# A change to a kernel

A Trainium2 kernel in raw Bass. Each change is traced through the code before it is run; then its result is given, and at the end why.

## The inputs

From the reference program:

~~~python
D_MODEL = 1024
BATCH = 1
SEQ = 512
DEPTH = 1
MEM_LEN = 256
CONV_WIDTH = 512
CONV_K = 3
HG_HEADS = 4
HG_F = 128
HG_I = 128
HG_QK = HG_HEADS * HG_F
HG_WIDTH = HG_HEADS * HG_I
HG_CHUNK = 32
MEM_HEADS = 4
MEM_HEAD_DIM = 128
MEM_WIDTH = MEM_HEADS * MEM_HEAD_DIM
N_BRANCH = 3
BRANCH_WIDTH = 512
D_FF = 4 * D_MODEL
ALPHA = (2.0 * DEPTH) ** 0.25
BETA = (8.0 * DEPTH) ** -0.25
LN_EPS = 1e-5
RMS_EPS = 1e-6
IN_SPLITS = (CONV_WIDTH, CONV_WIDTH, CONV_WIDTH, HG_QK, HG_QK, HG_WIDTH, HG_WIDTH, MEM_WIDTH, D_MODEL, D_MODEL, D_MODEL)
IN_COLS = sum(IN_SPLITS)
kernel_name = "hybrid_conv_hgrn2_memattn_postnorm"
_drawn_inputs = setup_inputs
def setup_inputs(seed: int = 0) -> dict:
    key = jax.random.key(seed)
    ks = jax.random.split(key, 20)
    nrm = jax.random.normal
    f32 = jnp.float32
    return {
        'x': nrm(ks[0], (BATCH, SEQ, D_MODEL), f32),
        'mem': nrm(ks[1], (BATCH, MEM_LEN, D_MODEL), f32),
        'lower_bounds': 0.02 * nrm(ks[2], (DEPTH, HG_QK), f32),
        'w_in': nrm(ks[3], (DEPTH, D_MODEL, IN_COLS), f32) * D_MODEL ** -0.5,
        'conv_w': nrm(ks[4], (DEPTH, CONV_K, CONV_WIDTH), f32) * CONV_K ** -0.5,
        'hg_norm_w': 1.0 + 0.02 * nrm(ks[5], (DEPTH, HG_I), f32),
        'w_mem_k': nrm(ks[6], (DEPTH, D_MODEL, MEM_WIDTH), f32) * D_MODEL ** -0.5,
        'w_mem_v': nrm(ks[7], (DEPTH, D_MODEL, MEM_WIDTH), f32) * (D_MODEL ** -0.5 * BETA),
        'w_branch': nrm(ks[8], (DEPTH, N_BRANCH, BRANCH_WIDTH, D_MODEL), f32) * (BRANCH_WIDTH ** -0.5 * BETA),
        'b_gate': 0.02 * nrm(ks[9], (DEPTH, N_BRANCH * D_MODEL), f32),
        'w_o': nrm(ks[10], (DEPTH, D_MODEL, D_MODEL), f32) * (D_MODEL ** -0.5 * BETA),
        'ln1_g': 1.0 + 0.02 * nrm(ks[11], (DEPTH, D_MODEL), f32),
        'ln1_b': 0.02 * nrm(ks[12], (DEPTH, D_MODEL), f32),
        'w_up': nrm(ks[13], (DEPTH, D_MODEL, D_FF), f32) * (D_MODEL ** -0.5 * BETA),
        'w_down': nrm(ks[14], (DEPTH, D_FF, D_MODEL), f32) * (D_FF ** -0.5 * BETA),
        'ln2_g': 1.0 + 0.02 * nrm(ks[15], (DEPTH, D_MODEL), f32),
        'ln2_b': 0.02 * nrm(ks[16], (DEPTH, D_MODEL), f32),
    }
def setup_inputs(seed=0):
    import zlib
    import numpy as np
    out = dict(_drawn_inputs(seed))
    spreads = {}
    factors = {'mem': 6.068,
     'hg_norm_w': 64.0,
     'w_mem_k': 6.932,
     'w_mem_v': 5.81,
     'b_gate': 8.0,
     'ln1_g': 7.595,
     'ln1_b': 7.854,
     'ln2_g': 8.165,
     'ln2_b': 8.173}
    for name, (base, spread) in spreads.items():
        noise = np.random.default_rng([zlib.crc32(name.encode()), seed]).standard_normal(out[name].shape)
        drawn = base * np.exp(spread * noise) if base else spread * noise
        out[name] = __import__('jax').numpy.asarray(drawn.astype(out[name].dtype))
    for name, factor in factors.items():
        out[name] = (out[name] * factor).astype(out[name].dtype)
    return out
~~~

## The kernel

This version passes the check below. Parts that the changes do not touch are left out, as marked.

~~~python
from contextlib import ExitStack
import concourse.bass as bass
from concourse import mybir
F32 = mybir.dt.float32
F32R = mybir.dt.float32r
U32 = mybir.dt.uint32
ALU = mybir.AluOpType
ACT = mybir.ActivationFunctionType
AX_X = mybir.AxisListType.X
P = 128
T = 512
D = 1024
KD = D // P
M = 256
WID = 512
HEADS = WID // P
TB = T // P
C = 32
NCH = T // C
QD = P // C
DFF = 4 * D
DEPTH = 1
ALPHA = (2.0 * DEPTH) ** 0.25
LN_EPS = 1e-5
RMS_EPS = 1e-6
SCALE = float(P) ** -0.5
SLAB = 2048
MAIN = 4
COL = dict(cb=0, cc=WID, ch=2 * WID, q=3 * WID, f=4 * WID, v=5 * WID, g=6 * WID, mq=7 * WID, gate=8 * WID)
PROJ = ["mq", "f", "q", "v", "g", "cc", "ch", "cb"]
S_PROJ, N_PROJ = 4, len(PROJ)
S_GATE, N_GATE = S_PROJ + 2 * N_PROJ, 6
S_OUT = S_GATE + 3 * N_GATE
S_MLP, N_MLP = S_OUT + 4, 11
G_MLP = DFF // D
M_PROJ, M_GATE = 8, 8 + 2 * 16
M_OUT = M_GATE + 3 * 16
M_MLP = M_OUT + 8
AUX_PRO = [("t%d" % i, 4 + i % 4) for i in range(13)]
AUX_HALF = ([("as%d" % b, 4 + b) for b in range(4)] + [("pt%d" % b, 4 + b) for b in range(4)]
            + [("pv0", 4), ("pv1", 5), ("sc0", 4), ("sc1", 5), ("ko0", 6), ("ko1", 7), ("kv0", 6), ("kv1", 7)]
            + [("out0", 4), ("out1", 5), ("ms0", 6), ("ms1", 7)])
AUX_LN = [("x%d%d" % (b, j), 4 + 2 * (b % 2) + j) for b in range(TB) for j in range(2)]
PRODUCTS = ("m1", "m5", "m6", "m3", "m2", "m7", "m4")
FORM_OF = dict(m1=0, m2=1, m5=2, m7=3, m6=4, m3=5, m4=0)
FORMS = 6
UP_SLABS = 4
PAIRS = 4
DOWN_BANK = dict(m1=4, m6=4, m7=4, m4=4, m5=6, m3=6, m2=0)
DOWN_OPENS = ("m1", "m5", "m2")
LAST_READ = dict(m6="m1", m7="m6", m4="m7", m3="m5")
SHARED = ((2, 0), (2, 1), (3, 0), (0, 0))
LAST_BLOCKS = (2, 3, 0)
LAST_FOUR = (("m7", 0), ("m4", 0), ("m7", 1), ("m4", 1))
def made(g, name, r):
    at = 2 * PRODUCTS.index(name) + r
    if g == G_MLP - 1 and (name, r) in LAST_FOUR:
        at = 2 * len(PRODUCTS) - 4 + LAST_FOUR.index((name, r))
    return 2 * len(PRODUCTS) * g + at + 1
def down_bank(g, name):
    return 2 if g == G_MLP - 1 and name == "m4" else DOWN_BANK[name]
def down_slab(g, name):
    return S_MLP + g * N_MLP + UP_SLABS + PRODUCTS.index(name)
def uses(bank, seq):
    return sum(1 for _, b in seq if b == bank)
class Aux:
    def __init__(self, seq, before):
        self.seq = seq
        self.index = {n: i for i, (n, _) in enumerate(seq)}
        self.bank = dict(seq)
        self.first = sum(len(s) * r for s, r in before)
        self.before = {b: sum(uses(b, s) * r for s, r in before) for b in range(4, 8)}
    def done(self, name, it=0):
        return it * len(self.seq) + (self.first + self.index[name] + 1)
    def earlier(self, name, it=0):
        b = self.bank[name]
        return it * uses(b, self.seq) + (self.before[b] + uses(b, self.seq[:self.index[name]]))
    def read(self, name, it=0):
        return self.earlier(name, it) + 1
PRO = Aux(AUX_PRO, [])
HALF = Aux(AUX_HALF, [(AUX_PRO, 1)])
LNT = Aux(AUX_LN, [(AUX_PRO, 1), (AUX_HALF, 2)])
def build(nc, x, mem, lower_bounds, w_in, conv_w, hg_norm_w, w_mem_k, w_mem_v, w_branch, b_gate, w_o,
          ln1_g, ln1_b, w_up, w_down, ln2_g, ln2_b, out):
    ds = bass.ds
    with ExitStack() as ctx:
        def sb(name, shape, dt=F32):
            return ctx.enter_context(nc.sbuf_tensor(name, shape, dt))
        def sem(name):
            return ctx.enter_context(nc.semaphore(name))
# ... lines 91 to 102 left out
        PT_ROW = (6, 7, 10, 11)
# ... lines 104 to 110 left out
        def heads2(n):
            return two[:, n, :].rearrange("p (h t) -> p h t", h=2)
# ... lines 113 to 119 left out
        def chunks(buf):
            return buf.rearrange("p h (n c) -> p (h n) c", c=C)
# ... lines 122 to 132 left out
        mem_k = small[:, 7168:8192].rearrange("p (h m) -> p h m", h=HEADS)
        mem_v = small[:, 8192:9216].rearrange("p (b w) -> p b w", b=2)
        causal_f = small[:, 0:P]
        ones_f = small[:, P:2 * P]
        raw_v = small[:, 256:256 + 2 * SLAB].rearrange("p (e n) -> p e n", e=2)
        merged = small[:, 0:4096].rearrange("p (k t) -> p k t", k=KD)
        ln_par = small[:, 4096:8192].rearrange("p (n d) -> p n d", n=4)
        raw_a = small[:, 0:SLAB]
        raw_b = small[:, SLAB:2 * SLAB]
        raw_c = small[:, 2 * SLAB:3 * SLAB]
        h_kept = small[:, 8192:9216].rearrange("p (j t) -> p j t", j=PAIRS)
        form_hi, form_lo = (y.rearrange("p (f a) t -> p f (a t)", f=FORMS) for y in (y_hi, y_lo))
        ident = sb("ident", [P, P])
        ones = sb("ones", [P, P], F32R)
        scan_keep = sb("scan_keep", [P, T], mybir.dt.uint8)
        causal = sb("causal", [P, P], U32)
        par = sb("par", [P, 41])
        CONV_W, LB, NORM_W = 24, 36, 40
        lbw = sb("lbw", [P, 6, HEADS])
        eps = sb("eps", [P, 2])
        smx = sb("smx", [P, 4, TB, 2])
        decay = sb("decay", [P, 2 * TB, QD])
        decays = sb("decays", [P, 2 * TB, QD + 1])
        stats = sb("stats", [P, 2, 6])
        mv = sb("mv", [P, 2])
        lnw = sb("lnw", [P, 2])
        last_norm = lbw[:, 0:3, :]
        bank = [ctx.enter_context(nc.psum_tensor("bank%d" % n, [P, T], F32))[:, :] for n in range(8)]
# ... lines 161 to 180 left out
        (ident_ready, consts_ready, lb_diff, lb_exp, lb_ready, transposed_hi, negmax_ready, probs_ready, vhalf_ready,
         logf_ready, diffs_ready, exps_ready, sig_q, operands, attn_hi, khalf_ready, half_hi, qm_rounded, pt_rounded, sq_split, sig_g,
         conv_hi, sq_ready, rstd_ready, hgrn_ready, hgrn_hi, branch_split, merge_done, merged_hi,
         merged_split, var_ready, std_ready, x1_ready, x1_hi, resid_ready,
         y_ready, dve_chain, pool_chain, state_step, conv_tapped, ln_step, front_hi, front_lo) = (sem(n) for n in names)
        a_landed, b_landed = sem("a_landed"), sem("b_landed")
        c_landed, sums_made = sem("c_landed"), sem("sums_made")
        up_done, up_read = sem("up_done"), sem("up_read")
        h_squared, form_step, forms_made = sem("h_squared"), sem("form_step"), sem("forms_made")
        forms_hi, forms_ready = sem("forms_hi"), sem("forms_ready")
        kept_hi, kept_ready = sem("kept_hi"), sem("kept_ready")
        down_done, down_read = sem("down_done"), sem("down_read")
        scales_ready, scaled, shared_ready = sem("scales_ready"), sem("scaled"), sem("shared_ready")
        shared_step, var_two, std_two = sem("shared_step"), sem("var_two"), sem("std_two")
        OPERANDS = 10
        def proj_round(half):
            return half * 4 + 2
        def gate_round(i):
            return i * 4 + 10
        OUT_ROUND = 22
        def mlp_round(g):
            return g * 4 + 24
        def main_of(eng, rnd, t):
            eng.wait_ge(tile_done, rnd * MAIN + (t + 1))
            return bank[t % MAIN]
        def main_copied(eng, rnd, t):
            eng.wait_ge(main_read[t % MAIN], rnd + (t // MAIN + 1))
        def aux_of(eng, phase, name, it=0):
            eng.wait_ge(aux_done, phase.done(name, it))
            return bank[phase.bank[name]]
        def aux_copied(eng, phase, name, it=0):
            eng.wait_ge(aux_read[phase.bank[name]], phase.read(name, it))
        block = ctx.enter_context(nc.Block())
        def rows(w):
            return w.rearrange("(k p) c -> p k c", p=P)
        win, wup, wout = rows(w_in[0]), rows(w_up[0]), rows(w_o[0])
        wdn = w_down[0].rearrange("(k two p) c -> p two k c", two=2, p=P)
        def down_block(g, k, n):
            return wdn[:, k - 1, g * PAIRS:(g + 1) * PAIRS, (n - 1) * WID:n * WID]
        def as_block(buf):
            return buf.rearrange("p (k c) -> p k c", k=PAIRS)
# ... lines 222 to 226 left out
        def direct_slab(g, d):
            return S_MLP + g * N_MLP + d if d < UP_SLABS else down_slab(g, "m2")
        @block.sync
        def _(sp):
            def load(s, r, src, k):
                if not isinstance(s, int) or s >= 2:
                    sp.wait_ge(slab_lo, s - 1)
                if len(src.shape) == 4:
                    src = src.rearrange("p k n c -> p k (n c)")
                sp.dma_start(raw[:, r, :].rearrange("p (k c) -> p k c", k=k), src).then_inc(slab_landed[r], 16)
# ... lines 237 to 247 left out
            def x_load(e):
                part = slice(e * WID, (e + 1) * WID)
                sp.dma_start(x_tok[:, :, part], x_t[:, :, part]).then_inc(x_landed[e], 16)
# ... lines 251 to 277 left out
            def direct(g, d, src, k):
                n = S_MLP + 5 * g + d
                if n < S_MLP + 2:
                    sp.wait_ge(slab_lo, n - 1)
                else:
                    before = 5 * g + d - 2
                    sp.wait_ge(slab_lo, direct_slab(before // 5, before % 5) + 1)
                sp.dma_start(raw[:, n % 2, :].rearrange("p (k c) -> p k c", k=k), src).then_inc(slab_landed[n % 2], 16)
            def up_load(g, j):
                direct(g, j, wup[:, :, g * D + j * 256:g * D + (j + 1) * 256], KD)
            for g in range(G_MLP):
# ... lines 289 to 292 left out
                else:
                    sp.wait_ge(slab_lo, down_slab(g - 1, "m4") + 1)
                sp.dma_start(as_block(raw_a), down_block(g, 1, 1)).then_inc(a_landed, 16)
                if g:
                    sp.wait_ge(slab_lo, down_slab(g - 1, "m7") + 1)
                sp.dma_start(as_block(raw_b), down_block(g, 2, 2)).then_inc(b_landed, 16)
                if g == 0:
# ... lines 300 to 306 left out
            def store(b, e):
                part = slice(e * WID, (e + 1) * WID)
                sp.dma_start(out_t[b][:, part], resid[:, b, part]).then_inc(stored, 16)
# ... lines 310 to 322 left out
        @block.gpsimd
        def _(pool):
            chain = [0]
            def after(ins):
                ins.then_inc(pool_chain, 1)
                chain[0] += 1
                pool.wait_ge(pool_chain, chain[0])
            after(pool.memset(ident[:], 0.0))
            pool.affine_select(out=ident[:], in_=ident[:], compare_op=ALU.not_equal, fill=1.0, base=0,
                               pattern=[[-1, P]], channel_multiplier=1).then_inc(ident_ready, 1)
            after(pool.memset(ones_f, 1.0))
            pool.tensor_copy(ones[:], ones_f)
            pool.memset(scan_keep[:], 1)
            pool.memset(eps[:, 0:1], LN_EPS)
            pool.memset(eps[:, 1:2], RMS_EPS)
            pool.memset(sc_causal, 0.0)
            pool.memset(decays[:, :, 0:1], 1.0)
            after(pool.memset(causal_f, 0.0))
            pool.memset(scan_keep[:].rearrange("p (n c) -> p n c", c=C)[:, :, 0:1], 0)
            after(pool.affine_select(out=causal_f, in_=causal_f, compare_op=ALU.is_gt, fill=1.0, base=0,
                                     pattern=[[-1, P]], channel_multiplier=1))
            pool.tensor_copy(causal[:], causal_f).then_inc(consts_ready, 1)
            for half in range(2):
                def parts(src, high, low, n, ready):
                    pool.tensor_copy(high, src).then_inc(half_hi, 1)
                    pool.wait_ge(half_hi, n)
                    pool.tensor_tensor(low, src, high.bitcast(F32), ALU.subtract).then_inc(ready, 1)
                if half == 0:
                    for t in range(4):
                        main_copied(pool, 0, t)
                else:
                    pool.wait_ge(aux_done, HALF.done("as3", half - 1))
                parts(mem_k[:, 2 * half:2 * half + 2, :], mk_hi, mk_lo, 2 * half + 1, khalf_ready)
                if half == 0:
                    for t in range(4, 8):
                        main_copied(pool, 0, t)
                else:
                    pool.wait_ge(aux_done, HALF.done("pv1", half - 1))
                parts(mem_v[:, :, half * 256:(half + 1) * 256], mv_hi, mv_lo, 2 * half + 2, vhalf_ready)
            pool.wait_ge(branch_split, 8)
            pool.memset(merged, 0.0).then_inc(merge_done, 1)
            for b in range(TB):
                pool.wait_ge(aux_done, LNT.done("x%d1" % b))
                pool.tensor_scalar(resid[:, b, :], resid[:, b, :], ALPHA, 1.0, ALU.mult, ALU.mult)\
                    .then_inc(resid_ready, 1)
            for n, (b, e) in enumerate(SHARED):
                part = slice(e * WID, (e + 1) * WID)
                pool.wait_ge(scaled, n + 1)
                pool.tensor_tensor(resid[:, b, part], resid[:, b, part], ln_par[:, 2, part], ALU.mult)\
                    .then_inc(shared_step, 1)
                pool.wait_ge(shared_step, n + 1)
                pool.tensor_tensor(resid[:, b, part], resid[:, b, part], ln_par[:, 3, part], ALU.add)\
                    .then_inc(shared_ready, 1)
        @block.scalar
        def _(act):
            def hi(s, slot, tiles=None):
                r = slot_raw[0]
                if tiles is not None:
                    act.wait_ge(tile_done, tiles)
                act.wait_ge(slab_landed[r], s * 8 - (16 + 8 * r))
                act.activation(w_hi[:, slot, :], raw[:, r, :], ACT.Copy).then_inc(slab_hi, 1)
                slot_raw[0] = 1 - r
            slot_raw = [0]
            def part_hi(slot, part, landed, ready):
                act.wait_ge(landed, 16)
                act.activation(w_hi[:, slot, part], raw[:, slot, part], ACT.Copy).then_inc(ready, 1)
            for j in range(4):
                src = aux_of(act, PRO, "t%d" % j).rearrange("p (k m) -> p k m", k=2)
                act.activation(memt_hi[:, 2 * j:2 * j + 2, :], src, ACT.Copy).then_inc(transposed_hi, 1)
                part_hi(0, slice(j * WID, (j + 1) * WID), front_landed[j], front_hi if j < 3 else slab_hi)
            part_hi(1, slice(0, SLAB // 2), front_landed[4], front_hi)
            part_hi(1, slice(SLAB // 2, SLAB), front_landed[5], slab_hi)
            def value_hi(e):
                act.wait_ge(value_landed[e], 16)
                act.activation(w_hi[:, 2 + e, :], raw_v[:, e], ACT.Copy).then_inc(slab_hi, 1)
            def x_parts(ks):
                for k in ks:
                    act.activation(x_hi[:, k, :], aux_of(act, PRO, "t%d" % (4 + k)), ACT.Copy)\
                        .then_inc(transposed_hi, 1)
            value_hi(0)
            for s in range(4):
# ... lines 404 to 410 left out
                for c in range(2):
                    src = main_of(act, 0, 2 * s + c)[:, 0:M]
                    dst = mem_k[:, 2 * s + c, :] if s < 2 else mem_v[:, c, (s - 2) * 256:(s - 1) * 256]
                    act.activation(dst, src, ACT.Copy).then_inc(main_read[(2 * s + c) % MAIN], 1)
            act.wait_ge(lb_diff, 1)
            act.activation(lbw[:, 1, :], lbw[:, 0, :], ACT.Exp).then_inc(lb_exp, 1)
            with act.Fori(0, 2) as half:
                s0 = half * N_PROJ + S_PROJ
                rnd = proj_round(half)
                def hi_next(r):
                    hi(s0 + (r + 2), (r + 2) % 4, rnd * MAIN + (2 * r - 2))
                hi_next(0)
                act.wait_ge(slab_lo, s0 + 3)
                for h in range(2):
                    act.activation(qm_hi[:, h, :], main_of(act, rnd, h), ACT.Copy).then_inc(qm_rounded, 1)
                hi_next(1)
                for h in range(2):
                    t = main_of(act, rnd, 2 + h)
                    act.activation(lf[:, h, :], t, ACT.Sigmoid)
                    act.activation(kk[:, h, :], t, ACT.Sigmoid, scale=-1.0).then_inc(main_read[2 + h], 1)
                main_copied(act, rnd, 3)
                act.wait_ge(lb_ready, 1)
                for h in range(2):
                    act.activation(lf[:, h, :], lf[:, h, :], ACT.Ln, bias=lbw[:, 4, ds(half * 2 + h, 1)],
                                   scale=lbw[:, 5, ds(half * 2 + h, 1)]).then_inc(logf_ready, 1)
                for b in range(TB):
                    act.wait_ge(negmax_ready, half * TB + (b + 1))
# ... lines 438 to 446 left out
                act.activation(ee, aa, ACT.Exp).then_inc(exps_ready, 1)
                act.activation(aa, aa, ACT.Exp, scale=-1.0).then_inc(exps_ready, 1)
                act.wait_ge(diffs_ready, half * 2 + 2)
                act.activation(bc, bc, ACT.Exp).then_inc(exps_ready, 1)
                act.activation(lf, lf, ACT.Exp).then_inc(exps_ready, 1)
                for b in range(TB):
                    act.activation(y_hi[:, PT_ROW[b], :], aux_of(act, HALF, "pt%d" % b, half), ACT.Copy).then_inc(pt_rounded, 1)
                hi_next(3)
                for j in range(2):
                    t = main_of(act, rnd, 6 + j).rearrange("p (b h v) -> p b h v", b=2, h=2)
                    act.activation(v_tok[:, 2 * j:2 * j + 2], t, ACT.Copy).then_inc(main_read[2 + j], 1)
                aux_of(act, HALF, "pv1", half)
                for h in range(2):
                    act.activation(y_hi[:, ds(half * 2 + (8 + h), 1), :], bank[4 + h],
                                   ACT.Copy).then_inc(attn_hi, 1)
                hi_next(4)
                act.wait_ge(operands, half * OPERANDS + 7)
# ... lines 464 to 466 left out
                for h in range(2):
                    act.activation(conv_u[:, h, :], main_of(act, rnd, 10 + h), ACT.Copy)\
                        .then_inc(main_read[2 + h], 1)
                    if h == 0:
                        for g in range(2):
                            t = aux_of(act, HALF, "ko%d" % g, half).rearrange("p (b f) -> p b f", b=TB)
                            act.activation(kout_t[:, g], t, ACT.Copy).then_inc(aux_read[6 + g], 1)
                hi_next(6)
                hi_next(7)
# ... lines 476 to 479 left out
                for h in range(2):
                    act.activation(o_rstd[:, h, :], aux_of(act, HALF, "ms%d" % h, half), ACT.Ln,
                                   bias=eps[:, 1:2], scale=1.0 / P).then_inc(aux_read[6 + h], 1)
                for h in range(2):
                    aux_copied(act, HALF, "ms%d" % h, half)
# ... lines 485 to 498 left out
                def hi_gate(r):
                    hi(s0 + (r + 2), (r + 2) % 3, rnd * MAIN + free[r])
# ... lines 501 to 511 left out
            def merged_parts(h):
                for k in range(4 * h, 4 * h + 4):
                    act.wait_ge(merge_done, 1 + 2 * KD + k + 1)
                    act.activation(y_hi[:, k, :], merged[:, k, :], ACT.Copy).then_inc(merged_hi, 1)
            with act.Fori(0, 2) as i:
                gates(i, False)
# ... lines 518 to 521 left out
            def norm(n):
                act.wait_ge(var_ready, n + 1)
                act.activation(lnw[:, 0:1], mv[:, 1:2], ACT.Sqrt, bias=eps[:, 0:1]).then_inc(std_ready, 1)
            def x1_parts(b):
                for j in range(2):
                    t = aux_of(act, LNT, "x%d%d" % (b, j)).rearrange("p (k t) -> p k t", k=4)
                    act.activation(x_hi[:, 4 * j:4 * j + 4, b * P:(b + 1) * P], t, ACT.Copy).then_inc(x1_hi, 1)
            norm(0)
            norm(1)
# ... lines 531 to 538 left out
            def split(s, src):
                act.activation(w_hi[:, (s - S_MLP) % 4, :], src, ACT.Copy).then_inc(slab_hi, 1)
            def direct_hi(g, d):
                n = S_MLP + 5 * g + d
                act.wait_ge(slab_landed[n % 2], 16 * (n // 2 - 1))
                split(direct_slab(g, d), raw[:, n % 2, :])
            def up_hi(g, j):
                if g == 0:
                    act.wait_ge(tile_done, mlp_round(0) * MAIN)
                else:
                    act.wait_ge(down_done, made(g - 1, PRODUCTS[3 + j], 1))
                direct_hi(g, j)
            def down_hi(g, name):
                p = PRODUCTS.index(name)
                if p < UP_SLABS:
                    act.wait_ge(up_done, 8 * g + 2 * p + 2)
                else:
                    act.wait_ge(down_done, made(g, PRODUCTS[p - 4], 1))
                if name == "m2":
                    direct_hi(g, 4)
                    return
                if name == "m1":
                    act.wait_ge(a_landed, 16 * (g + 1))
                elif name == "m3":
                    act.wait_ge(b_landed, 16 * (g + 1))
                else:
                    act.wait_ge(sums_made, 4 * g + ("m5", "m6", "m4", "m7").index(name) + 1)
                split(down_slab(g, name), raw_b if name in ("m3", "m7") else raw_a)
            def even_tile(g, j):
                n = 8 * g + 2 * j
                act.wait_ge(up_done, n + 1)
                if n:
                    act.wait_ge(forms_ready, n // 2)
                act.activation(h_forms[:, 0:2, :], bank[(2 * j) % MAIN].rearrange("p (a t) -> p a t", a=2), ACT.Relu)\
                    .then_inc(up_read, 1)
                act.wait_ge(up_read, n + 1)
                act.activation(h_forms[:, 0:2, :], h_forms[:, 0:2, :], ACT.Square).then_inc(h_squared, 1)
            def odd_tile(g, j):
                n = 8 * g + 2 * j + 1
                act.wait_ge(up_done, n + 1)
                act.activation(h_forms[:, 3:5, :], bank[(2 * j + 1) % MAIN].rearrange("p (a t) -> p a t", a=2), ACT.Relu)\
                    .then_inc(up_read, 1)
                act.wait_ge(up_read, n + 1)
                act.activation(h_forms[:, 2, :], h_forms[:, 4, :], ACT.Square)
                act.activation(h_kept[:, j, :], h_forms[:, 3, :], ACT.Square).then_inc(h_squared, 1)
            def forms_to_hi(g, j):
                act.wait_ge(forms_made, 4 * g + j + 1)
                act.activation(form_hi[:, :, j * 256:(j + 1) * 256], h_forms[:, 1:7, :], ACT.Copy).then_inc(forms_hi, 1)
            def mlp(g):
                if g == 0:
                    up_hi(0, 2)
                up_hi(g, 3)
                for j in range(PAIRS):
                    even_tile(g, j)
                    odd_tile(g, j)
                    if j < 3:
                        down_hi(g, PRODUCTS[j])
                    forms_to_hi(g, j)
                down_hi(g, "m3")
                down_hi(g, "m2")
                act.activation(form_hi[:, FORM_OF["m4"], :], h_kept.rearrange("p j t -> p (j t)"), ACT.Copy)\
                    .then_inc(kept_hi, 1)
                down_hi(g, "m7")
                down_hi(g, "m4")
                if g < G_MLP - 1:
                    for j in range(3):
                        up_hi(g + 1, j)
                else:
                    for n, b in enumerate(LAST_BLOCKS):
                        act.wait_ge(var_two, n + 1)
                        act.activation(last_norm[:, n, 1:2], last_norm[:, n, 1:2], ACT.Sqrt, bias=eps[:, 0:1])\
                            .then_inc(std_two, 1)
                        act.wait_ge(scales_ready, n + 1)
                        for e in range(2):
                            if (b, e) in SHARED:
                                part = slice(e * WID, (e + 1) * WID)
                                act.activation(resid[:, b, part], resid[:, b, part], ACT.Identity,
                                               bias=last_norm[:, n, 3:4], scale=last_norm[:, n, 2:3])\
                                    .then_inc(scaled, 1)
                    norm(TB)
            for g in range(G_MLP):
                mlp(g)
        @block.vector
        def _(dve):
            raw_slot = [0]
            def lo(s, slot):
                r = raw_slot[0]
                dve.wait_ge(slab_hi, s + 1)
                dve.tensor_tensor(w_lo[:, slot, :], raw[:, r, :], w_hi[:, slot, :].bitcast(F32), ALU.subtract)\
                    .then_inc(slab_lo, 1)
                raw_slot[0] = 1 - r
            def low_of(dst, src, high):
                return dve.tensor_tensor(dst, src, high.bitcast(F32), ALU.subtract)
            def part_lo(slot, part, high, n, ready):
                dve.wait_ge(high, n)
                low_of(w_lo[:, slot, part], raw[:, slot, part], w_hi[:, slot, part]).then_inc(ready, 1)
# ... lines 635 to 646 left out
            def value_lo(e):
                dve.wait_ge(slab_hi, 2 + e + 1)
                low_of(w_lo[:, 2 + e, :], raw_v[:, e], w_hi[:, 2 + e, :]).then_inc(slab_lo, 1)
            def x_parts(ks):
                for k in ks:
                    n = "t%d" % (4 + k)
                    dve.wait_ge(transposed_hi, 4 + k + 1)
                    low_of(x_lo[:, k, :], bank[PRO.bank[n]], x_hi[:, k, :]).then_inc(aux_read[PRO.bank[n]], 1)
# ... lines 655 to 664 left out
            dve.wait_ge(lb_exp, 1)
            dve.reciprocal(lbw[:, 2, :], lbw[:, 1, :]).then_inc(dve_chain, 1)
            dve.wait_ge(dve_chain, 1)
            dve.tensor_tensor(lbw[:, 3, :], lbw[:, 1, :], lbw[:, 2, :], ALU.mult).then_inc(dve_chain, 1)
# ... lines 669 to 674 left out
            CHAIN_HALF = 15
            STATES_HALF = 4
            with dve.Fori(0, 2) as half:
# ... lines 678 to 680 left out
                def link(ins):
                    ins.then_inc(dve_chain, 1)
                    chain[0] += 1
                    return chain[0]
                def linked(n):
                    dve.wait_ge(dve_chain, half * CHAIN_HALF + (3 + n))
                def omlb(h):
                    return lbw[:, 5, ds(half * 2 + h, 1)]
# ... lines 689 to 745 left out
                k_out = lf.rearrange("p h (b c) -> p (h b) c", b=TB)
                def over(q, width):
                    return decay[:, :, q:q + 1].to_broadcast((P, 2 * TB, width))
                dve.tensor_tensor(k_two[:, :, 0:C], k_out[:, :, 0:C], over(1, C), ALU.mult)
# ... lines 750 to 769 left out
                for h in range(2):
                    t = bank[4 + h].rearrange("p (b t) -> p b t", b=TB)
                    dve.copy_predicated(sc_causal[:, h], seen, t).then_inc(aux_read[4 + h], 1)
                dve.tensor_tensor(k_out[:, :, 0:3 * C], k_three, over(3, 3 * C), ALU.mult).then_inc(operands, 1)
                dve.tensor_tensor(q_block.rearrange("p h (b q c) -> p (h b) q c", b=TB, q=QD),
                                  qq.rearrange("p h (b q c) -> p (h b) q c", b=TB, q=QD),
# ... lines 776 to 802 left out
                    def tap(n, h=h):
                        return par[:, ds(half * 2 + (CONV_W + 4 * n + h), 1)]
# ... lines 805 to 855 left out
            def merged_parts(h):
                for k in range(4 * h, 4 * h + 4):
                    dve.wait_ge(merged_hi, k + 1)
                    low_of(y_lo[:, k, :], merged[:, k, :], y_hi[:, k, :]).then_inc(merged_split, 1)
# ... lines 860 to 865 left out
            ln_chain = [0]
            def ln_link(ins):
                ins.then_inc(ln_step, 1)
                ln_chain[0] += 1
                dve.wait_ge(ln_step, ln_chain[0])
            def half_of(b, e):
                return resid[:, b, e * WID:(e + 1) * WID]
# ... lines 873 to 886 left out
            def stats_of(rnd, t, b, e):
                main_copied(dve, rnd, t)
                st = dve.bn_stats(stats[:, e, :], half_of(b, e))
                if e == 1:
                    ln_link(st)
            def x1_parts(b):
                for j in range(2):
                    dve.wait_ge(x1_hi, 2 * b + j + 1)
                    n = "x%d%d" % (b, j)
                    part = (slice(None), slice(4 * j, 4 * j + 4), slice(b * P, (b + 1) * P))
                    low_of(x_lo[part], bank[LNT.bank[n]].rearrange("p (k t) -> p k t", k=4), x_hi[part])\
                        .then_inc(aux_read[LNT.bank[n]], 1)
            dve.wait_ge(x_again, 16)
            dve.wait_ge(ln_landed, 64)
            def mixed(b, e):
                w = 2 * b + e
                z = resid[:, b, e * WID:(e + 1) * WID]
                dve.scalar_tensor_tensor(z, z, ALPHA, main_of(dve, OUT_ROUND, w), ALU.mult, ALU.add)\
                    .then_inc(main_read[w % MAIN], 1)
# ... lines 906 to 918 left out
            def step(ins):
                ins.then_inc(form_step, 1)
                steps[0] += 1
                dve.wait_ge(form_step, steps[0])
            def mlp_lo(s, src):
                dve.wait_ge(slab_hi, s + 1)
                low_of(w_lo[:, (s - S_MLP) % 4, :], src, w_hi[:, (s - S_MLP) % 4, :]).then_inc(slab_lo, 1)
            def up_lo(g, j):
                mlp_lo(S_MLP + g * N_MLP + j, raw[:, (S_MLP + 5 * g + j) % 2, :])
            def down_lo(g, name):
                src = raw[:, (S_MLP + 5 * g + 4) % 2, :] if name == "m2" else raw_b if name in ("m3", "m7") else raw_a
                mlp_lo(down_slab(g, name), src)
            def sum_of(g, name):
                to = raw_b if name == "m7" else raw_a
                if name in ("m5", "m7"):
                    dve.wait_ge(c_landed, 16 * (g + 1))
                    other = raw_c
                elif name == "m6":
                    dve.wait_ge(b_landed, 16 * (g + 1))
                    other = raw_b
                else:
                    n = S_MLP + 5 * g + 4
                    dve.wait_ge(slab_landed[n % 2], 16 * (n // 2 - 1))
                    other = raw[:, n % 2, :]
                dve.tensor_tensor(to, to, other, ALU.add).then_inc(sums_made, 1)
            def forms(g, j):
                dve.wait_ge(h_squared, 8 * g + 2 * j + 2)
                a21, a11, a12, m5, m7, m6, m3 = (h_forms[:, n, :] for n in range(7))
                dve.tensor_tensor(m7, a11, a21, ALU.subtract)
                step(dve.tensor_tensor(m5, a21, h_kept[:, j, :], ALU.subtract))
                step(dve.tensor_tensor(m6, m5, a11, ALU.subtract))
                dve.tensor_tensor(m3, m6, a12, ALU.add).then_inc(forms_made, 1)
            def forms_lo(g, j):
                dve.wait_ge(forms_hi, 4 * g + j + 1)
                part = slice(j * 256, (j + 1) * 256)
                low_of(form_lo[:, :, part], h_forms[:, 1:7, :], form_hi[:, :, part]).then_inc(forms_ready, 1)
            def half_two(b, e):
                buf = smx if b < 2 else decay
                at = buf[:].rearrange("p a b c -> p (a b c)") if b < 2 else buf[:].rearrange("p a b -> p (a b)")
                return at[:, 12 * (b % 2) + 6 * e:12 * (b % 2) + 6 * e + 6]
            def both_two(b):
                buf = smx if b < 2 else decay
                at = buf[:].rearrange("p a b c -> p (a b c)") if b < 2 else buf[:].rearrange("p a b -> p (a b)")
                return at[:, 12 * (b % 2):12 * (b % 2) + 12]
            def down_add(g, name, r):
                b = r if name in ("m5", "m7", "m4") else 2 + r
                e = 0 if name in ("m1", "m2", "m4") else 1
                op = ALU.subtract if name in ("m6", "m7") else ALU.add
                dve.wait_ge(resid_ready, b + 1)
                dve.wait_ge(down_done, made(g, name, r))
                if made(g, name, r) > 1:
                    dve.wait_ge(down_read, made(g, name, r) - 1)
                if g == G_MLP - 1 and name == "m7":
                    z = half_of(b, 0)
                    dve.tensor_tensor(z, z, bank[DOWN_BANK[name] + r], ALU.add)
                z = half_of(b, e)
                dve.tensor_tensor(z, z, bank[down_bank(g, name) + r], op).then_inc(down_read, 1)
            def half_stats(g, name, r):
                b = r if name in ("m5", "m7", "m4") else 2 + r
                e = 0 if name in ("m1", "m2", "m4") else 1
                dve.wait_ge(down_read, made(g, name, r))
                ln_link(dve.bn_stats(half_two(b, e), half_of(b, e)))
            def moments(n, b):
                dve.bn_aggr(last_norm[:, n, 0:2], both_two(b)).then_inc(var_two, 1)
                dve.wait_ge(var_two, n + 1)
                dve.tensor_scalar(last_norm[:, n, 3:4], last_norm[:, n, 0:1], -1.0, None, ALU.mult)
            def scales(n):
                dve.wait_ge(std_two, n + 1)
                ln_link(dve.reciprocal(last_norm[:, n, 2:3], last_norm[:, n, 1:2]))
                dve.tensor_scalar(last_norm[:, n, 3:4], last_norm[:, n, 3:4], last_norm[:, n, 2:3], None, ALU.mult)\
                    .then_inc(scales_ready, 1)
            def own_begin(n, b, e):
                z = half_of(b, e)
                dve.scalar_tensor_tensor(z, z, last_norm[:, n, 0:1], ln_par[:, 2, e * WID:(e + 1) * WID],
                                         ALU.subtract, ALU.mult)
            def own_end(n, b, e):
                z = half_of(b, e)
                dve.scalar_tensor_tensor(z, z, last_norm[:, n, 2:3], ln_par[:, 3, e * WID:(e + 1) * WID],
                                         ALU.mult, ALU.add).then_inc(y_ready, 1)
            def norm_two(n, b):
                dve.bn_aggr(mv[:], both_two(b)).then_inc(var_ready, 1)
                dve.wait_ge(var_ready, TB + n + 1)
                for e in range(2):
                    dve.scalar_tensor_tensor(half_of(b, e), half_of(b, e), mv[:, 0:1],
                                             ln_par[:, 2, e * WID:(e + 1) * WID], ALU.subtract, ALU.mult)
                dve.wait_ge(std_ready, TB + n + 1)
                ln_link(dve.reciprocal(lnw[:, 1:2], lnw[:, 0:1]))
                for e in range(2):
                    dve.scalar_tensor_tensor(half_of(b, e), half_of(b, e), lnw[:, 1:2],
                                             ln_par[:, 3, e * WID:(e + 1) * WID], ALU.mult, ALU.add)\
                        .then_inc(y_ready, 1)
            def mlp(g, last):
                if g == 0:
                    up_lo(0, 2)
                up_lo(g, 3)
                for j in range(PAIRS):
                    forms(g, j)
                    if j < 3:
                        down_lo(g, PRODUCTS[j])
                    forms_lo(g, j)
                    if j < 3:
                        sum_of(g, ("m5", "m6", "m4")[j])
                down_lo(g, "m3")
                for name in ("m1", "m5"):
                    for r in range(2):
                        down_add(g, name, r)
                sum_of(g, "m7")
                down_lo(g, "m2")
                dve.wait_ge(kept_hi, g + 1)
                low_of(form_lo[:, FORM_OF["m4"], :], h_kept.rearrange("p j t -> p (j t)"), form_hi[:, FORM_OF["m4"], :])\
                    .then_inc(kept_ready, 1)
                down_add(g, "m6", 0)
                down_lo(g, "m7")
                down_add(g, "m6", 1)
                down_add(g, "m3", 0)
                if last:
                    half_stats(g, "m3", 0)
                down_lo(g, "m4")
                down_add(g, "m3", 1)
                if last:
                    half_stats(g, "m3", 1)
                else:
                    up_lo(g + 1, 0)
                down_add(g, "m2", 0)
                if last:
                    half_stats(g, "m2", 0)
                    moments(0, 2)
                down_add(g, "m2", 1)
                if last:
                    last_rows(g)
                    return
                up_lo(g + 1, 1)
                for r in range(2):
                    down_add(g, "m7", r)
                up_lo(g + 1, 2)
                for r in range(2):
                    down_add(g, "m4", r)
            def last_rows(g):
                scales(0)
                half_stats(g, "m2", 1)
                moments(1, 3)
                own_begin(1, 3, 1)
                down_add(g, "m7", 0)
                scales(1)
                own_end(1, 3, 1)
                half_stats(g, "m7", 0)
                down_add(g, "m4", 0)
                half_stats(g, "m4", 0)
                moments(2, 0)
                own_begin(2, 0, 1)
                scales(2)
                own_end(2, 0, 1)
                down_add(g, "m7", 1)
                half_stats(g, "m7", 1)
                down_add(g, "m4", 1)
                half_stats(g, "m4", 1)
                norm_two(0, 1)
            for g in range(G_MLP):
                mlp(g, g == G_MLP - 1)
        @block.tensor
        def _(pe):
            def begin(rnd, t):
                r = rnd + t // MAIN
                if not isinstance(r, int) or r > 0:
                    pe.wait_ge(main_read[t % MAIN], r)
                return bank[t % MAIN]
            def begin_aux(phase, name, it=0):
                n = phase.earlier(name, it)
                if not isinstance(n, int) or n > 0:
                    pe.wait_ge(aux_read[phase.bank[name]], n)
                return bank[phase.bank[name]]
            def slab(s):
                pe.wait_ge(slab_lo, s + 1)
            def three(dst, a, b, first, last, goes_on=False):
                pe.matmul(dst, a[0], b[0], start=first, stop=False, skip_group_check=goes_on)
                pe.matmul(dst, a[0], b[1], start=False, stop=False, skip_group_check=goes_on)
                return pe.matmul(dst, a[1], b[0], start=False, stop=last, skip_group_check=goes_on)
            def w_part(slot, at, n):
                return w_hi[:, slot, at:at + n], w_lo[:, slot, at:at + n]
            def both(hi_, lo_, *at):
                return hi_[at], lo_[at]
            ALL = slice(None)
            def mem_transposed(j):
                pe.wait_ge(mem_landed[j], 16)
                t = begin_aux(PRO, "t%d" % j)
                for k in range(2):
                    for b in range(2):
                        c = (2 * j + k) * P
                        tr = pe.transpose(t[:, (2 * k + b) * P:(2 * k + b + 1) * P], mem_tok[:, b, c:c + P],
                                          ident[:])
                tr.then_inc(aux_done, 1)
            def x_transposed(ks):
                for k in ks:
                    t = begin_aux(PRO, "t%d" % (4 + k))
                    for b in range(TB):
                        tr = pe.transpose(t[:, b * P:(b + 1) * P], x_tok[:, b, k * P:(k + 1) * P], ident[:])
                    tr.then_inc(aux_done, 1)
            def keep_busy(n):
                for _ in range(n):
                    pe.transpose(bank[3][:, 0:P], ident[:], ident[:])
# ... lines 1119 to 1164 left out
            def feature_part(dst, tokens, slot, c):
                for k in range(KD):
                    mm = three(dst[:, tokens], w_part(slot, k * 256 + c * P, P), both(x_hi, x_lo, ALL, k, tokens),
                               k == 0, k == KD - 1)
                return mm
            def feature_tile(rnd, t, slot, c, among=None):
                dst = begin(rnd, t)
                for k in range(KD):
                    mm = three(dst, w_part(slot, k * 256 + c * P, P), both(x_hi, x_lo, ALL, k),
                               k == 0, k == KD - 1)
                    if k == KD - 1:
                        mm.then_inc(tile_done, 1)
                    if among is not None:
                        among(k)
# ... lines 1179 to 1183 left out
                def blk(b):
                    return slice(b * P, (b + 1) * P)
                def slab_tiles(j):
                    slab(s0 + j)
                    for c in range(2):
                        feature_tile(rnd, 2 * j + c, j % 4, c)
# ... lines 1190 to 1242 left out
                def scores_among(h):
                    def step(k):
                        if k != 4:
                            return
                        if h == 0:
                            pe.wait_ge(operands, half * OPERANDS + 8)
                        begin_aux(HALF, "sc%d" % h, half)
                        scores(h).then_inc(aux_done, 1)
                    return step
                def keys_among(k):
                    if k == 4:
                        pe.wait_ge(operands, half * OPERANDS + 9)
                        for h in range(2):
                            t = begin_aux(HALF, "ko%d" % h, half)
                            for b in range(TB):
                                tr = pe.transpose(t[:, blk(b)], lf[:, h, blk(b)], ident[:])
                            tr.then_inc(aux_done, 1)
                def updates_among(k):
                    if k == 3:
                        for h in range(2):
                            main_copied(pe, rnd, 6 + h)
                        for h in range(2):
                            t = begin_aux(HALF, "kv%d" % h, half)
                            for b in range(TB - 1):
                                mm = pe.matmul(t[:, blk(b)], kout_t[:, h, b, :], v_tok[:, b, h, :], start=True,
                                               stop=True)
                            mm.then_inc(aux_done, 1)
# ... lines 1270 to 1318 left out
            def token_chunk(dst, b, e, k, slots):
                return three(dst, both(y_hi, y_lo, ALL, k, slice(b * P, (b + 1) * P)),
                             w_part(slots[e][k // 4], (k % 4) * WID, WID), k == 0, k == KD - 1)
            def token_tiles(rnd, t0, slots, first):
                for b in range(TB):
                    for e in range(2):
                        dst = begin(rnd, t0 + 2 * b + e)
                        for k in range(KD):
                            if b == 0:
                                first(e, k)
                            mm = token_chunk(dst, b, e, k, slots)
                        mm.then_inc(tile_done, 1)
            def x1_transposed(b):
                pe.wait_ge(x1_ready, 2 * (b + 1))
                for j in range(2):
                    t = begin_aux(LNT, "x%d%d" % (b, j))
                    for k in range(4):
                        c = (4 * j + k) * P
                        tr = pe.transpose(t[:, k * P:(k + 1) * P], resid[:, b, c:c + P], ident[:])
                    tr.then_inc(aux_done, 1)
# ... lines 1339 to 1373 left out
            def up_tile(g, u):
                n = 8 * g + u
                pe.wait_ge(up_read, n - MAIN + 1)
                if g and u < 2:
                    pe.wait_ge(down_read, made(g - 1, "m2", u))
                s = S_MLP + g * N_MLP + u // 2
                if u % 2 == 0:
                    slab(s)
                feature_part(bank[u % MAIN], slice(0, T), (s - S_MLP) % 4, u % 2).then_inc(up_done, 1)
            def down_part(g, name, r, pairs):
                dst = bank[down_bank(g, name) + r]
                opens = name in DOWN_OPENS or down_bank(g, name) != DOWN_BANK[name]
                slot = (down_slab(g, name) - S_MLP) % 4
                for j in pairs:
                    mm = three(dst, both(form_hi, form_lo, ALL, FORM_OF[name],
                                         slice(j * 256 + r * P, j * 256 + (r + 1) * P)),
                               w_part(slot, j * WID, WID), opens and j == 0, j == PAIRS - 1, not opens)
                return mm
            def down_ready(g, name, r):
                if down_bank(g, name) != DOWN_BANK[name]:
                    pe.wait_ge(up_read, 8 * (g + 1))
                elif name in LAST_READ:
                    pe.wait_ge(down_read, made(g, LAST_READ[name], r))
                elif name == "m2":
                    pe.wait_ge(up_read, 8 * g + 5 + r)
                elif g:
                    pe.wait_ge(down_read, made(g - 1, "m4" if name == "m1" else "m3", r))
            def down(g):
                for name in ("m1", "m5"):
# ... lines 1403 to 1412 left out
                def row(name, r):
                    slab(down_slab(g, name))
                    if name == "m4":
                        pe.wait_ge(kept_ready, g + 1)
                    down_ready(g, name, r)
                    down_part(g, name, r, range(PAIRS)).then_inc(down_done, 1)
# ... lines 1419 to 1428 left out
_INS = ["x", "mem", "lower_bounds", "w_in", "conv_w", "hg_norm_w", "w_mem_k", "w_mem_v", "w_branch", "b_gate",
        "w_o", "ln1_g", "ln1_b", "w_up", "w_down", "ln2_g", "ln2_b"]
def kernel(**inputs):
# ... lines 1432 to 1437 left out
    for name in _INS:
        a = _np.ascontiguousarray(inputs[name])
        arrays[f"in_{name}_dram"] = a
        args.append(nc.dram_tensor(f"in_{name}_dram", a.shape, _mybir.dt.from_np(a.dtype), kind="ExternalInput").ap())
    args.append(nc.dram_tensor("out_dram", inputs["x"].shape, _mybir.dt.float32, kind="ExternalOutput").ap())
# ... lines 1443 to 1446 left out
~~~

## The check

Each version is built for the chip and then run in the instruction-level simulator with its race detector on. The run must end, and the outputs must be finite and agree with the reference within bounds. A version can fail by a data race, a semaphore race, a deadlock, NaN or inf, wrong values, a read of memory that it has not written, or a refusal by the build. The simulator fills memory that was never written with NaN and refuses most reads of bytes that still belong to an earlier tile.

## Change 1, to the kernel above

~~~diff
--- before.py
+++ after.py
@@ -142,6 +142,8 @@
         raw_c = small[:, 2 * SLAB:3 * SLAB]
         h_kept = small[:, 8192:9216].rearrange("p (j t) -> p j t", j=PAIRS)
         form_hi, form_lo = (y.rearrange("p (f a) t -> p f (a t)", f=FORMS) for y in (y_hi, y_lo))
+        with nc.sbuf_tensor("over", [P, 128], F32R) as over:
+            pass
         ident = sb("ident", [P, P])
         ones = sb("ones", [P, P], F32R)
         scan_keep = sb("scan_keep", [P, T], mybir.dt.uint8)
@@ -332,6 +334,7 @@
                                pattern=[[-1, P]], channel_multiplier=1).then_inc(ident_ready, 1)
             after(pool.memset(ones_f, 1.0))
             pool.tensor_copy(ones[:], ones_f)
+            pool.tensor_copy(over[:], ones_f)
             pool.memset(scan_keep[:], 1)
             pool.memset(eps[:, 0:1], LN_EPS)
             pool.memset(eps[:, 1:2], RMS_EPS)
~~~

### Trace

1. The diff has two hunks.
 - Hunk 1, in `build`: `with nc.sbuf_tensor("over", [P, 128], F32R) as over: pass`. It takes an SBUF tensor of 128 partitions × 512 bytes and leaves its context at once, just before `ident = sb("ident", [P, P])`.
 - Hunk 2, in the gpsimd block: `pool.tensor_copy(over[:], ones_f)` is placed after `pool.tensor_copy(ones[:], ones_f)`. It reads `small[:, 128:256]`, writes `over`, and carries no increment. No semaphore, bank or loop index changes.

2. Where does `over` live? Every lasting tensor goes through `sb`, which does `ctx.enter_context(nc.sbuf_tensor(...))` and holds its bytes until the ExitStack closes. `over` is instead closed by `pass`, and a closed context gives its space back. The next allocation is `ident`, [128, 128] F32, 128 × 4 = 512 bytes per partition. `over` is 128 × 4 = 512 bytes as well. Both start from the same free point, so `over` covers exactly `ident`, bytes 0 to 511 of each partition. No later tensor is touched. Net growth of SBUF is 0 bytes, so space is not a question.

3. Is the new operand legal? GpSimd reads and writes SBUF only here. Source and destination are both [128, 128]. F32 into F32R is the pairing already used by `pool.tensor_copy(ones[:], ones_f)`. The handle `over` stays a Python name after the block, so `over[:]` still yields an address. No printed line makes the builder refuse it.

4. Is the source ready? `after(pool.memset(ones_f, 1.0))` increments `pool_chain` to 2 and waits for 2, so `ones_f` has landed. The next writer of `small[:, 128:256]` cannot be placed entirely, since the loads into `small` are partly left out, but the Pool reader sits beside the existing `ones` copy. `pool.memset(sc_causal, 0.0)` and the memset of `causal_f` (`small[:, 0:128]`) do not overlap columns 128 to 255. The source side yields nothing certain.

5. Who writes the destination before the new copy? `after(pool.memset(ident[:], 0.0))` brings the chain to 1. Then `pool.affine_select(out=ident[:], ...)` ends in `.then_inc(ident_ready, 1)`. Pool never waits on `ident_ready`; its next wait, `pool_chain` 2, is met by the `ones_f` memset. The affine select and the new copy are on one engine, with that wait on a later Pool instruction standing between them, so this pair keeps its order. The order leaves 1.0 in all 128 × 128 places instead of the diagonal.

6. Who reads `ident`? The tensor queue: `keep_busy` does `pe.transpose(bank[3][:, 0:P], ident[:], ident[:])`; `mem_transposed(j)` waits `mem_landed[j]` and passes `ident[:]`; `x_transposed`, `keys_among` and `x1_transposed` do so too. `ident_ready` reaches 1 when the affine select finishes, before the new copy is issued. The PE wait itself is among lines left out, yet that increment exists to release readers of `ident`.

7. Can anything order the new write against these reads? The copy has no `then_inc`. The next Pool signal that follows it is `consts_ready`, attached to the last `causal` copy, several instructions later. For a PE read to be ordered after the write, PE would need to wait on `consts_ready` before the first transpose; the printed `mem_transposed` waits only on its DMA. For the write to be ordered after the reads, Pool would need to wait on `aux_done` or a bank read; its first such wait is `main_copied(pool, 0, t)`, far later. With `ident_ready` at 1, PE may stream `ident` while Pool stores ones there. That is a read and a write of the same 512 bytes per partition with nothing between them.

8. What if the write wins on the clock? Then a transpose takes an all-ones matrix in place of the identity. If the write falls between transposes, only the later ones break. So wrong contents of `ident` follow as a second consequence.

9. Remaining places: `ones`, `scan_keep`, `eps` and `decays` keep separate bytes. No wait was removed or retargeted, so no semaphore count moves and no deadlock arises. `ident` is fully written before any read, so there is no read of memory that was never written, though reads after the copy meet bytes that `over` wrote last.

10. Ranking: the unordered Pool write against the PE reads of `ident` comes first; wrong transposes come after it. The one reservation is the unseen PE wait before the first transpose: a wait on `consts_ready` there would end this race and still leave the wrong contents of `ident`. The separate `ident_ready` signal speaks against that. The forecast is a data race on the bytes shared by `over` and `ident`.

Verdict before the run: it fails with a data race (chance of passing: 3 in 100).

### Result

The version failed with a data race.

~~~text
RaceCondition: Single-core race (core 0)
WRITE(over) without proper synchronization with prior op READ(ident) which is PE instruction #2, but this WRITE is only synchronized with PE instructions through #0.
Prior Instruction I-2616 :  PE Matmult out=[dt.float32@bank3_set:[[512, 128], [1, 128]]] in=[dt.float32@ident_set:[[128, 128], [1, 128]], dt.float32@ident_set:[[128, 128], [1, 128]]] start_tensor_calc=True stop_tensor_calc=True is_transpose=True tile_size=(128, 128) tile_position=(0, 0) 
Current Instruction I-322 :  PL TensorCopy out=[dt.float32r@over_set:[[128, 128], [1, 128]]] in=[dt.float32@small_set+128:[[9216, 128], [1, 128]]] 
~~~

## Trying a fix

Step 7 found this: READ(ident) is the bank3 transpose, PE instruction #2, and WRITE(over), I-322, is synchronized with PE only through #0. A repair must end the unread `over` write before `ident` is made; reordering needs no extra SBUF, unlike a lasting `over`.

~~~diff
--- before.py
+++ after.py
@@ -330,10 +330,10 @@
                 chain[0] += 1
                 pool.wait_ge(pool_chain, chain[0])
+            after(pool.memset(ones_f, 1.0))
+            after(pool.tensor_copy(over[:], ones_f))
             after(pool.memset(ident[:], 0.0))
             pool.affine_select(out=ident[:], in_=ident[:], compare_op=ALU.not_equal, fill=1.0, base=0,
                                pattern=[[-1, P]], channel_multiplier=1).then_inc(ident_ready, 1)
-            after(pool.memset(ones_f, 1.0))
             pool.tensor_copy(ones[:], ones_f)
-            pool.tensor_copy(over[:], ones_f)
             pool.memset(scan_keep[:], 1)
             pool.memset(eps[:, 0:1], LN_EPS)
~~~

The copy into `over` completes before the memset of `ident`, and `ident_ready` follows both, so transposes see the finished identity. `ones` still reads a landed `ones_f`. No bytes are added. `pool_chain` gains one increment, which `after` counts itself; only an unseen absolute wait on it elsewhere could suffer. The earlier `ones_f` memset could meet a left-out user of `small`, which is unlikely at the kernel's start. Chance of passing: 93 in 100.

The patched version passed the check.

The run bears out that the copy into `over`, finished before the memset of `ident`, leaves no race; the patched version was not run on a chip. The patch cures the fault. It gives up the value in `over`, which the memset then overwrites and nothing printed reads, and `ident` is made behind two more waited steps. The word "must" in the try is too strong: taking the copy into `over` out again would also end the race, as in the kernel before the change, which passed. The instruction numbers that the try credits to step 7 come from the message; step 7 foresaw only the unordered pair. The remarks on left-out users of `small` and on a left-out wait on `pool_chain` rest on lines that are not printed.

## Why change 1 failed

The deciding rule comes from the message and the Trainium skill's architecture overview: engines run independently and only semaphores order them. Before the change these reads of `ident` were protected by having no Pool write to its bytes after the `affine_select` that raises `ident_ready`.

A chip would be harmed too: the code leaves ones in all of `ident` while later transposes such as `x1_transposed` still read it, and the Trainium skill's TensorE page gives the transpose as `in.T @ identity`. The values were not run.

The trace in hindsight. Steps 2, 5 and 7 decided it: shared bytes, a late Pool write, and no wait on PE before it.

Step 7 is false where it says "The next Pool signal that follows it is `consts_ready`". The `causal_f` memset raises `pool_chain` to 3 and the second `affine_select` raises it to 4 first; printed code waits on these only in Pool, so the finding stands.

Steps 6, 7 and 9 leaned on the left-out PE wait before the first transpose. The result settles step 10's reservation: at least one PE read of `ident` is unordered with the write. Step 8's second consequence was not run. In the patched version the diagonal is written after the ones, so that second fault is gone too.

To carry over. When an added SBUF tensor's context closes before later allocations, find which tensor takes its bytes, then check that every access through the old handle is ordered against each engine that writes or reads the new one. Order alone is not enough: a write through the old handle must also come before the new tensor's contents are made or after their last read.
